# A change to a kernel

A Trainium2 kernel in raw Bass. Each change is traced through the code before it is run; then its result is given, and at the end why.

## The inputs

From the reference program:

~~~python
D_MODEL = 1024
BATCH = 1
SEQ = 512
DEPTH = 1
DEC_BATCH = 8
DEC_SEQ = 1
PAST_LEN = 512
PAGE_SIZE = 128
SSD_HEADS = 16
SSD_HEAD_DIM = 64
SSD_WIDTH = SSD_HEADS * SSD_HEAD_DIM
SSD_GROUPS = 2
SSD_STATE = 128
SSD_CONV = 4
SSD_CONV_DIM = SSD_WIDTH + 2 * SSD_GROUPS * SSD_STATE
SSD_CHUNK = 128
SC_WIDTH = 512
SC_CONV = 3
SB_HEADS = 8
SB_HEAD_DIM = 64
SB_WIDTH = SB_HEADS * SB_HEAD_DIM
SB_BLOCK = 128
SB_BIAS_INIT = -6.0
N_BRANCHES = 3
D_FF = 2816
EPS = 1e-6
IN_SPLITS = (N_BRANCHES * D_MODEL, SSD_WIDTH, SSD_CONV_DIM, SSD_HEADS,
             SC_WIDTH, SC_WIDTH, SC_WIDTH, SB_WIDTH, SB_WIDTH, SB_WIDTH)
IN_COLS = sum(IN_SPLITS)
kernel_name = "hybrid_ssd_shortconv_stickbreaking_macaron_step"
~~~

The reference program's inputs, by name, type and shape:

~~~text
x_prompt: float32 [1, 512, 1024]
x_sample: float32 [8, 1, 1024]
cache_sb_k: float32 [1, 40, 128, 8, 64]
cache_sb_v: float32 [1, 40, 128, 8, 64]
page_table: int32 [8, 4]
state_ssd: float32 [1, 8, 16, 64, 128]
state_ssd_conv: float32 [1, 8, 3, 1536]
state_sc_conv: float32 [1, 8, 2, 512]
ffn1_norm: float32 [1, 1024]
ffn1_w_gate: float32 [1, 1024, 2816]
ffn1_w_up: float32 [1, 1024, 2816]
ffn1_w_down: float32 [1, 2816, 1024]
mix_norm: float32 [1, 1024]
w_in: float32 [1, 1024, 8720]
gate_bias: float32 [1, 3072]
ssd_conv_w: float32 [1, 4, 1536]
ssd_conv_b: float32 [1, 1536]
ssd_dt_bias: float32 [1, 16]
ssd_a_log: float32 [1, 16]
ssd_d: float32 [1, 16]
ssd_norm: float32 [1, 1024]
sc_conv_w: float32 [1, 3, 512]
sb_q_norm: float32 [1, 64]
sb_k_norm: float32 [1, 64]
sb_logit_bias: float32 [1, 8]
w_proj_a: float32 [1, 1024, 1024]
w_proj_b: float32 [1, 512, 1024]
w_proj_c: float32 [1, 512, 1024]
w_out: float32 [1, 1024, 1024]
ffn2_norm: float32 [1, 1024]
ffn2_w_gate: float32 [1, 1024, 2816]
ffn2_w_up: float32 [1, 1024, 2816]
ffn2_w_down: float32 [1, 2816, 1024]
~~~

## The kernel

This version passes the check below. Parts that the changes do not touch are left out, as marked.

~~~python
from contextlib import ExitStack
import concourse.bass as bass
from concourse import mybir
F32 = mybir.dt.float32
F32R = mybir.dt.float32r
I32 = mybir.dt.int32
ALU = mybir.AluOpType
ACT = mybir.ActivationFunctionType
AX_X = mybir.AxisListType.X
ds = bass.ds
P = 128
D = 1024
NP = 512
NS = 8
T = NP + NS
HALF = T // 2
DT = D // P
# ... lines 18 to 20 left out
HD = 64
SB_HEADS = 8
SB_T = SB_HEADS * HD // P
PAGES = 4
SSD_HEADS = 16
SSD_T = SSD_HEADS * HD // P
GROUPS = 2
GT = SSD_T // GROUPS
CH = NP // P
XBC_T = SSD_T + 2 * GROUPS
SC_T = 4
# ... lines 32 to 45 left out
GATES = 3 * DT
G_PRE, G_K, G_V, G_POST = 2, NS, NS, 2
G_PREP = GATES - G_PRE - G_K - G_V - G_POST
G0_PREP = G_PRE + G_K
# ... lines 50 to 56 left out
U_GATE, O_GATE = U_ATT + 8 * SB_T, O_ATT + 8 * SB_T
# ... lines 58 to 71 left out
        self.sem, self.n = sem, n
    def now(self, i, k=0):
        return self.n * i + (self.n + k + 1)
    def before(self, i, k=0):
# ... lines 76 to 78 left out
        self.eng, self.sem, self.n, self.step = eng, sem, 0, 0
# ... lines 80 to 88 left out
def build(nc, ins, outs):
    ctx = ExitStack()
    with ctx:
        def sb(name, shape, dt=F32):
            return ctx.enter_context(nc.sbuf_tensor(name, shape, dt))
        def sem(name):
            return ctx.enter_context(nc.semaphore(name))
# ... lines 96 to 103 left out
        rstd = sb("rstd", [P, T])
# ... lines 105 to 111 left out
        after = sb("after", [P, P])
# ... lines 113 to 115 left out
        conv_w = sb("conv_w", [P, 5, XBC_T])
# ... lines 117 to 121 left out
        eps = sb("eps", [P, 1])
        one = sb("one", [P, 1])
        table = sb("table", [1, NS * PAGES], I32)
        ps = ctx.enter_context(nc.psum_tensor("ps", [P, 8, 512], F32))
        flat = ps[:, :, :].rearrange("p b c -> p (b c)")
        def plan(at, *tenants):
            made = []
            for name, shape, dt in tenants:
                size = 4
                for n in shape[1:]:
                    size *= n
                made.append(nc.alloc_sbuf_tensor_at(name, shape, dt, offset=arena_at + at))
                at += (size + 31) // 32 * 32
            assert at <= ARENA, (tenants[0][0], at, ARENA)
            return made + [at]
# ... lines 137 to 141 left out
        gates, end_gates = plan(after_x, ("gates", [P, GATE_SLOTS, T], F32))
        assert end_gates <= ARENA - 4 * T * 48
        zs, yc, yb, xb, qdec, dt_t, la_t, end_branch = plan(
            0, ("zs", [P, SSD_T, T], F32), ("yc", [P, SB_T, T], F32), ("yb", [P, SC_T, T], F32),
            ("xb", [P, XBC_T, 3 + T], F32), ("qdec", [P, SB_T, NS], F32), ("dt_t", [SSD_HEADS, T], F32),
            ("la_t", [SSD_HEADS, T], F32))
        ysq, ysum, _ = plan(4 * T * (SSD_T + SB_T + SC_T), ("ysq", [P, 2, T], F32), ("ysum", [P, GROUPS, T], F32))
        qr, kr, vr, qh, kh, v_tok, zb, lg, spl, strict, _ = plan(
# ... lines 150 to 152 left out
        pages, q_row, qb, zd, lgd, spd, end_sample = plan(
# ... lines 154 to 156 left out
        expand, _ = plan(end_sample - 4 * 3 * 256 - 4 * NS * 512, ("expand", [SSD_HEADS, SSD_T, P], F32))
        (bt, ct, dt_tok, la_tok, cs_tok, to_end, ch_dec, cs_t, sprev, scprev, cdec, ctmp, dtda, dtda_t, xdd, bc_row,
         _) = plan(
            end_sample, ("bt", [P, GROUPS, NP], F32), ("ct", [P, GROUPS, NP], F32),
            ("dt_tok", [P, CH, SSD_HEADS], F32), ("la_tok", [P, CH, SSD_HEADS], F32),
            ("cs_tok", [P, CH, SSD_HEADS], F32), ("to_end", [P, CH, SSD_HEADS], F32),
            ("ch_dec", [P, CH, SSD_HEADS], F32), ("cs_t", [SSD_HEADS, T], F32),
# ... lines 164 to 174 stand in the diff
        head_cs = la_t[:, 0:NP], dt_t[:, 0:NP]
        def x_tile(t):
            return xb[:, t, 0:NP]
        x_kept = nc.dram_tensor("x_kept", (P, DT, T), F32, kind="Internal").ap()
        bc_kept = nc.dram_tensor("bc_kept", (2 * GROUPS * NS, P), F32, kind="Internal").ap()
        q_kept = nc.dram_tensor("q_kept", (SB_T * NS, P), F32, kind="Internal").ap()
        gates_kept = nc.dram_tensor("gates_kept", (P, GATES, T), F32, kind="Internal").ap()
        row_e, row_s, row_l = sq[0:SSD_HEADS, :], sumsq[0:SSD_HEADS, :], cs_t[:, :]
        def acc(o):
            return ps[:, 2 * (o % 2):2 * (o % 2) + 2, 0:HALF]
        def halves(ap):
            return ap.rearrange("p (a b) -> p a b", a=2)
# ... lines 187 to 200 left out
        xg_ready = sem("xg_ready")
# ... lines 202 to 204 left out
        rms_ready = sem("rms_ready")
        rstd_ready = sem("rstd_ready")
        x_saved = sem("x_saved")
# ... lines 208 to 213 left out
        def signal(name, n):
            signals.append(Signal(sem(name), n))
            return signals[-1]
# ... lines 217 to 239 left out
        kq_ready = signal("kq_ready", SLOTS)
# ... lines 241 to 247 left out
        pvd_done = signal("pvd_done", SLOTS)
# ... lines 249 to 258 left out
        bc_landed = sem("bc_landed")
        prep_d = sem("prep_d")
        prep_a = sem("prep_a")
# ... lines 262 to 267 stand in the diff
        xs_turned = signal("xs_turned", 2)
        xd_ready = signal("xd_ready", 2)
        xde_ready = signal("xde_ready", 2)
        states_ready = signal("states_ready", 2)
        hin_ready = signal("hin_ready", 2)
        hfin_written = [sem("hfin_written0"), sem("hfin_written1")]
        head_cs_ready = signal("head_cs_ready", 4)
        cs_spread = signal("cs_spread", 4)
        seg_ready = signal("seg_ready", 4)
        decay_ready = signal("decay_ready", 4)
        ecs_ready = signal("ecs_ready", 4)
        csc_ready = signal("csc_ready", 4)
        g_ready = signal("g_ready", 4)
        y_summed = signal("y_summed", 2)
# ... lines 282 to 288 stand in the diff
        ysum_ready = sem("ysum_ready")
        ysum_spread = sem("ysum_spread")
        yroot_ready = sem("yroot_ready")
# ... lines 292 to 305 left out
        def load_unit(u0, step, src, kt):
            s = u0 % STAGES
            nc.sync.wait_ge(unit_split, u0 + 1 + step)
            nc.sync.dma_start(stage[:, s, 0:kt, :], src).then_inc(w_landed[s], 16)
# ... lines 310 to 346 left out
        def gates_stored(eng, count):
            for b in range(2):
                eng.wait_ge(gate_kept[b], 16 + 8 * count)
# ... lines 350 to 359 left out
        def branches_stored(eng):
            for written in state_written:
                eng.wait_ge(written, 16 * SC_T)
            eng.wait_ge(hfin_written[0], 16 * SSD_T)
# ... lines 364 to 368 left out
        def _(sp):
# ... lines 370 to 378 left out
            def ffn_loads(n, u_a, u_b):
# ... lines 380 to 385 left out
                with sp.Fori(0, 2) as i:
                    for j in range(12):
                        k0, kt = DOWN_K[j % 3]
# ... lines 389 to 396 stand in the diff
                    if j == 5:
                        sp.wait_ge(qk_normed.sem, qk_normed.now(t, 1))
                        sp.dma_start(outs["k_t"][:, ds(t, 1), :], kh[:, :].unsqueeze(1)).then_inc(kv_written, 16)
                        sp.dma_start(outs["v_t"][:, ds(t, 1), :], vr[:, :].unsqueeze(1)).then_inc(kv_written, 16)
# ... lines 401 to 427 left out
            sp.dma_start(sprev[:, :, :, :], ins["ssd_prev"]).then_inc(conv_in, 16)
            sp.dma_start(scprev[:, :, :, :], ins["sc_prev"]).then_inc(conv_in, 16)
# ... lines 430 to 442 left out
            def load_state(t):
# ... lines 444 to 447 left out
                sp.dma_start(state[:, k, :, :], state_ap(ins["state_ssd"], t)).then_inc(state_landed[k], 16)
            def load_bc(g):
                for k, dst in enumerate((bb, cbb)):
                    rows = bc_kept[(GROUPS * k + g) * NS:(GROUPS * k + g + 1) * NS, :]
                    sp.dma_start(dst[:, :, :].rearrange("p b n -> p (b n)"),
                                 rows.rearrange("b n -> (b n)").partition_broadcast(P)).then_inc(bc_landed, 16)
# ... lines 454 to 461 left out
            sp.dma_start(outs["ssd_conv_p"], xb[:, :, NP:NP + 3]).then_inc(out_written, 16)
            sp.dma_start(outs["ssd_conv_s"][:, :, 2, :], xb[:, :, 3 + NP:3 + T]).then_inc(out_written, 16)
            sp.wait_ge(conv_in, 32)
            sp.dma_start(outs["ssd_conv_s"][:, :, 0:2, :], sprev[:, :, 1:3, :]).then_inc(out_written, 16)
            sp.dma_start(outs["sc_conv_s"][:, :, 0, :], scprev[:, :, 1, :]).then_inc(out_written, 16)
            for t in range(SSD_T):
# ... lines 468 to 475 left out
                sp.dma_start(outs["ssd_p"][:, P * t:P * t + P], hin[:, CH, :]).then_inc(hfin_written[0], 16)
                sp.wait_ge(state_ready.sem, state_ready.now(0, t))
                sp.dma_start(state_ap(outs["ssd_s"], t), state[:, t % 2, :, :]).then_inc(state_written[t % 2], 16)
            wait_sctail(sp)
            sp.dma_start(outs["sc_conv_p"], sctail[:, :, 0:2]).then_inc(out_written, 16)
            sp.dma_start(outs["sc_conv_s"][:, :, 1, :], sctail[:, :, 2:2 + NS]).then_inc(out_written, 16)
# ... lines 482 to 487 left out
            sp.wait_ge(x_saved, 16)
            sp.dma_start(x[:, :, :], x_kept).then_inc(x_back, 16)
# ... lines 490 to 498 left out
        def _(act):
            link = Chain(act, act_step)
            act.sem_inc(unit_done, SPLITS)
            def square(n, k):
                if n:
                    act.wait_ge(xg_ready, n * DT + k + 1)
                else:
# ... lines 506 to 515 stand in the diff
                        m = j // 2
                        h = 2 * i + (2 * a + m)
# ... lines 518 to 524 stand in the diff
                            nc.scalar.activation(silu[:, :], silu[:, :], ACT.Silu).then_inc(silu_ready, 1)
                        else:
                            nc.scalar.activation(hid_hi[:, ds(h, 1), :], prod[:, :].unsqueeze(1), ACT.Copy
# ... lines 528 to 541 left out
            for name, tile in (("gate_b", gate_b[:, :]), ("conv_w", conv_w[:, :, :]), ("sc_w", sc_w[:, :, :]),
                               ("qk_g", qk_g[:, :]), ("ssd_cols", ssd_cols[:, :, :]), ("ssd_rows", ssd_rows[:, :]),
                               ("table", table[:, :])):
                act.dma_start(tile, ins[name]).then_inc(landed, 16)
            act.dma_start(sb_bias[:, :], ins["sb_bias"].partition_broadcast(P)).then_inc(landed, 16)
# ... lines 547 to 555 stand in the diff
                def rms_inverse(k, dst):
                    act.wait_ge(qk_summed.sem, qk_summed.now(t, k))
                    link(nc.scalar.activation(halves(dst), ps[:, 4 + 2 * k:6 + 2 * k, 0:HALF], ACT.Ln,
                                              bias=eps[:, 0:1], scale=1.0 / HD))
                    nc.scalar.activation(dst, dst, ACT.Exp, scale=-0.5).then_inc(qk_root.sem, 1)
                def softplus_log(e):
                    act.wait_ge(z_biased.sem, z_biased.now(t, e))
                    link(nc.scalar.activation(lg[:, e, :], zb[:, e, :], ACT.Abs))
                    link(nc.scalar.activation(lg[:, e, :], lg[:, e, :], ACT.Exp, scale=-1.0))
                    nc.scalar.activation(lg[:, e, :], lg[:, e, :], ACT.Ln, bias=one[:, 0:1]).then_inc(log_ready.sem, 1)
                def weights(e):
                    act.wait_ge(tail_taken.sem, tail_taken.now(t, e))
                    nc.scalar.activation(zb[:, e, :], zb[:, e, :], ACT.Exp).then_inc(w_exped.sem, 1)
# ... lines 569 to 598 left out
            link(nc.scalar.activation(lgd[:, :, :, :], lgd[:, :, :, :], ACT.Exp, scale=-1.0))
            nc.scalar.activation(lgd[:, :, :, :], lgd[:, :, :, :], ACT.Ln, bias=one[:, 0:1]).then_inc(lgd_ready, 1)
            act.wait_ge(prep_d, 1)
            link(nc.scalar.activation(row_e, dt_t[:, :], ACT.Abs))
            nc.scalar.activation(row_e, row_e, ACT.Exp, scale=-1.0).then_inc(prep_a, 1)
            nc.scalar.activation(ssd_rows[:, 1:2], ssd_rows[:, 1:2], ACT.Exp).then_inc(prep_a, 1)
            pass_gate(G0_PREP)
            act.wait_ge(prep_d, 2)
            nc.scalar.activation(row_l, row_s, ACT.Ln).then_inc(prep_a, 1)
            act.wait_ge(wd_raw, 1)
            nc.scalar.activation(zd[:, :, :, :], zd[:, :, :, :], ACT.Exp).then_inc(wd_ready, 1)
            pass_gate(G0_PREP + 1)
            act.wait_ge(prep_d, 3)
            nc.scalar.activation(dtda_t[:, 1, :], la_t[:, NP:T], ACT.Exp).then_inc(prep_a, 1)
            pass_gate(G0_PREP + 2)
            act.wait_ge(prep_d, 5)
            nc.scalar.activation(to_end[:, :, :], to_end[:, :, :], ACT.Exp).then_inc(prep_a, 1)
            nc.scalar.activation(ch_dec[:, :, :], flat[:, 7 * 512:7 * 512 + CH * SSD_HEADS].rearrange(
                "p (c h) -> p c h", c=CH), ACT.Exp).then_inc(prep_a, 1)
            pass_gate(G0_PREP + 3)
            for k in range(4):
# ... lines 620 to 626 stand in the diff
            def pick(t, e):
                h = 2 * t + e
                act.wait_ge(cs_spread.sem, cs_spread.now(0, h - 2))
                nc.scalar.activation(head_cs[e], cs_t[:, 0:NP], ACT.Copy, scale=ident[0:SSD_HEADS, h:h + 1]
                                     ).then_inc(head_cs_ready.sem, 1)
            def decays(t, e):
                act.wait_ge(seg_ready.sem, seg_ready.now(0, 2 * t + e))
                nc.scalar.activation(csc[:, e, :], ps[:, (6, 4)[e], :], ACT.Exp).then_inc(ecs_ready.sem, 1)
                nc.scalar.activation(gbuf[:, e, :], gbuf[:, e, :], ACT.Exp).then_inc(decay_ready.sem, 1)
            act.wait_ge(prep_d, 7)
            for e in range(2):
                pick(0, e)
            with act.Fori(0, NS // SLOTS) as i:
                for b in range(SLOTS):
                    pass_gate(G0_V + b, SLOTS * i)
                    act.wait_ge(conv_ready.sem, conv_ready.now(i, b))
                    nc.scalar.activation(xb[:, ds(SLOTS * i + b, 1), 0:NP], (sq, sumsq)[b % 2][:, 0:NP].unsqueeze(1),
# ... lines 644 to 650 left out
            for t in range(SSD_T):
# ... lines 652 to 656 left out
                if t < SSD_T - 1:
# ... lines 658 to 660 left out
                if t == GT:
                    act.wait_ge(out_written, 64)
                if t >= GT:
                    for n in range(2 * (t - GT), min(2 * (t - GT) + 2, SSD_T - 1)):
                        square_y(n)
            def split_y(first, src, n, tiles):
                act.wait_ge(yprod_ready, n + 1)
                nc.scalar.activation(y_hi[:, first:first + tiles, :], src, ACT.Copy).then_inc(yhi_ready, 1)
            post = (U_POST - (GATES - G_POST), O_POST - (GATES - G_POST))
            pass_gate(GATES - 2, first=post)
            square_y(SSD_T - 1)
# ... lines 672 to 682 stand in the diff
                slot = n % GATE_SLOTS
                act.wait_ge(gate_landed[slot], 16 * (n // GATE_SLOTS + 1))
                nc.scalar.activation(gates[:, slot, :], gates[:, slot, :], ACT.Sigmoid, bias=gate_b[:, column:column + 1]
                                     ).then_inc(gate_open, 1)
            for c in range(DT):
# ... lines 688 to 693 stand in the diff
            for c in range(DT):
                round_unit(U_MERGE_A + c + 1, 0, DT)
# ... lines 696 to 704 left out
        def _(dve):
# ... lines 706 to 708 left out
            nc.vector.memset(eps[:, :], EPS).then_inc(consts_set, 1)
# ... lines 710 to 714 left out
            def make_xg(c, n, count):
                nc.vector.tensor_scalar(xg_hi[:, c, :], x[:, c, :], norms[:, n, c:c + 1], None, ALU.mult
                                        ).then_inc(xg_hi_ready, 1)
                dve.wait_ge(xg_hi_ready, count + 1)
# ... lines 719 to 728 stand in the diff
                def turn(a, i):
                    for j in range(4):
                        m = j // 2
                        h = 2 * i + (2 * a + m)
# ... lines 733 to 739 stand in the diff
                        else:
                            dve.wait_ge(silu_ready, h + (1 + (n - 1) * FT))
                            link(nc.vector.tensor_tensor(silu[:, :], silu[:, :], rstd[:, :], ALU.mult))
                            wait_unit(dve, u, 4 * i)
                            nc.vector.tensor_tensor(halves(prod[:, :]), acc(o), halves(silu[:, :]), ALU.mult
                                                    ).then_inc(acc_read, 1)
                            dve.wait_ge(hid_hi_ready, h + (1 + (n - 1) * FT))
                            nc.vector.tensor_tensor(hid_lo[:, ds(h, 1), :], prod[:, :].unsqueeze(1),
# ... lines 748 to 754 left out
            def add_to_x(c, o, factor, n):
                nc.vector.scalar_tensor_tensor(halves(x[:, c, :]), acc(o), factor, halves(x[:, c, :]),
                                               ALU.mult, ALU.add).then_inc(acc_read, 1)
# ... lines 758 to 769 left out
                dve.wait_ge(x_landed[c], 16)
                make_xg(c, 0, c)
# ... lines 772 to 778 stand in the diff
            wait_unit(dve, U_DT)
            dve.wait_ge(x_saved, 16)
            nc.vector.tensor_tensor(halves(dt_t[:, :]), acc(O_DT)[0:SSD_HEADS], halves(rstd[0:SSD_HEADS, :]), ALU.mult
                                    ).then_inc(acc_read, 1)
            nc.vector.memset(xb[:, :, 0:3], 0.0)
            link(nc.vector.tensor_tensor(strict[:, :], upto[:, :], ident[:, :], ALU.subtract))
            with dve.Fori(0, SB_T) as t:
# ... lines 786 to 793 left out
                def take_x(j):
                    take(5 + j, xb[:, ds(3 * t + j, 1), 3:3 + T].rearrange("p o (a b) -> p (o a) b", a=2))
                def bias_z(e):
                    dve.wait_ge(scored.sem, scored.now(t, e))
                    nc.vector.tensor_scalar(zb[:, e, :], flat[:, 2048:2048 + SCORES],
                                            sb_bias[:, ds(2 * t + e, 1)], None, ALU.add).then_inc(z_biased.sem, 1)
# ... lines 800 to 857 left out
                nc.vector.tensor_copy(yc[:, ds(t, 1), 0:NP], ps[:, 7:8, :]).then_inc(yc_ready.sem, 1)
# ... lines 859 to 874 left out
            for g in range(G_PRE):
                pass_gate(g)
                for k in range(GROUPS):
                    conv((bt, ct)[g][:, k, :], SSD_T + GROUPS * g + k).then_inc(bc_conved, 1)
# ... lines 879 to 891 left out
            nc.vector.tensor_scalar(dt_t[:, :], dt_t[:, :], ssd_rows[:, 0:1], None, ALU.add).then_inc(prep_d, 1)
# ... lines 893 to 899 left out
            nc.vector.tensor_scalar(row_s, row_e, 1.0, None, ALU.add).then_inc(prep_d, 1)
            dve.wait_ge(prep_d, 2)
            link(nc.vector.scalar_tensor_tensor(la_t[:, :], row_s, -1.0, row_e, ALU.add, ALU.subtract))
            take_gate(U_GATE + G0_PREP, O_GATE + G0_PREP, G0_PREP)
# ... lines 904 to 908 left out
            link(nc.vector.reciprocal(row_s, row_s))
            link(nc.vector.tensor_tensor(la_t[:, :], la_t[:, :], row_s, ALU.mult))
            link(nc.vector.tensor_tensor(row_l, row_l, la_t[:, :], ALU.subtract))
            link(nc.vector.scalar_tensor_tensor(dt_t[:, :], dt_t[:, :], 0.0, row_l, ALU.max, ALU.add))
            nc.vector.tensor_copy(dtda_t[:, 0, :], dt_t[:, NP:T])
            nc.vector.tensor_scalar(la_t[:, :], dt_t[:, :], ssd_rows[:, 1:2], -1.0, ALU.mult, ALU.mult
                                    ).then_inc(prep_d, 1)
            pass_gate(G0_PREP + 1)
            dve.wait_ge(prep_p, 1)
            tok = "p (c h) -> p c h"
# ... lines 919 to 924 stand in the diff
                                    ALU.subtract).then_inc(prep_d, 1)
            pass_gate(G0_PREP + 3)
            dve.wait_ge(prep_p, 3)
# ... lines 928 to 943 stand in the diff
                link.loop(i, 3 * SLOTS)
                for b in range(SLOTS):
                    pass_gate(G0_V + b, SLOTS * i)
                    t = ds(SLOTS * i + b, 1)
                    conved = (sq, sumsq)[b % 2][:, 0:NP].unsqueeze(1)
# ... lines 949 to 952 left out
                    link(nc.vector.tensor_scalar(conved, xb[:, t, 0:NP], conv_w[:, 0, t], conv_w[:, 4, t], ALU.mult,
                                                 ALU.add))
                    for k in range(1, 4):
                        tap_ = nc.vector.scalar_tensor_tensor(conved, xb[:, t, k:k + NP], conv_w[:, k, t], conved,
                                                              ALU.mult, ALU.add)
# ... lines 958 to 962 left out
            nc.vector.memset(hin[:, 0, :], 0.0)
            nc.vector.memset(scx[:, 0:2], 0.0)
            pvd = ps[:, 7, 0:NS * SB_HEADS].rearrange("p (b t e) -> p e t b", b=NS, t=SB_T)
            for e in range(2):
                rows = slice(HD * e, HD * e + HD)
                nc.vector.tensor_copy(yc[rows, :, NP:T], pvd[rows, e]).then_inc(yc_sampled, 1)
# ... lines 969 to 978 left out
            dve.wait_ge(cb_ready, GROUPS)
# ... lines 980 to 987 left out
            def tile_states(t):
# ... lines 989 to 991 left out
                last = nc.vector.tensor_copy(hin[:, 1, :], ps[:, 5, 0:P])
                for c in range(1, CH):
                    link(last)
                    for e in range(2):
                        cols = slice(HD * e, HD * e + HD)
                        last = nc.vector.scalar_tensor_tensor(
                            hin[:, c + 1, cols], hin[:, c, cols], ch_dec[:, c, 2 * t + e:2 * t + e + 1],
                            ps[:, 5, P * c + HD * e:P * c + HD * e + HD], ALU.mult, ALU.add)
                last.then_inc(hin_ready.sem, 1)
            def head_seg(t, e):
                h = 2 * t + e
                dve.wait_ge(cs_spread.sem, cs_spread.now(0, h))
                for c in range(CH):
                    last = nc.vector.tensor_scalar(gbuf[:, e, P * c:P * c + P], ps[:, (6, 4)[e], P * c:P * c + P],
                                                   cs_tok[:, c, h:h + 1], 0.0, ALU.subtract, ALU.min)
                last.then_inc(seg_ready.sem, 1)
            def head_g(t, e):
                dve.wait_ge(decay_ready.sem, decay_ready.now(0, 2 * t + e))
                nc.vector.tensor_tensor(gbuf[:, e, :], gbuf[:, e, :], cb[:, t // GT, :], ALU.mult
                                        ).then_inc(g_ready.sem, 1)
            def tile_y(t):
                x_t = x_tile(t)
# ... lines 1014 to 1026 stand in the diff
                link(nc.vector.scalar_tensor_tensor(ydec[:, :], cdec[:, t, :], ssd_cols[:, 0, t:t + 1], ydec[:, :],
                                                    ALU.mult, ALU.add))
                nc.vector.tensor_tensor(zs[:, t, NP:T], zs[:, t, NP:T], ydec[:, :], ALU.mult
                                        ).then_inc(sample_done.sem, 1)
            def sc_unit(it, j):
                u, o = U_SSD + 3 * it + j, O_SSD + 3 * it + j
                wait_unit(dve, u)
                if j == 0:
                    scaled(halves(silu[:, :]), o).then_inc(acc_read, 1)
                    wait_output(dve, o)
                    link(nc.vector.tensor_tensor(silu[:, :], silu[:, :], rstd[:, :], ALU.mult))
                elif j == 1:
                    nc.vector.tensor_tensor(halves(scx[:, 2:2 + T]), acc(o), halves(silu[:, :]), ALU.mult
                                            ).then_inc(acc_read, 1)
                    wait_output(dve, o)
                    nc.vector.tensor_copy(sctail[:, it, :], scx[:, NP:2 + T]).then_inc(sc_tail_copied, 1)
                    link(nc.vector.tensor_scalar(prod[:, 0:NP], scx[:, 0:NP], sc_w[:, 0, it:it + 1], None, ALU.mult))
                    for n in range(1, 3):
                        link(nc.vector.scalar_tensor_tensor(prod[:, 0:NP], scx[:, n:n + NP], sc_w[:, n, it:it + 1],
                                                            prod[:, 0:NP], ALU.mult, ALU.add))
                    link(nc.vector.tensor_scalar(prod[:, NP:T], scx[:, 2 + NP:2 + T], sc_w[:, 2, it:it + 1], None,
                                                 ALU.mult))
                    for n in range(2):
                        link(nc.vector.scalar_tensor_tensor(prod[:, NP:T], scprev[:, it, n, :],
                                                            sc_w[:, n, it:it + 1], prod[:, NP:T], ALU.mult, ALU.add))
                    link(nc.vector.tensor_tensor(prod[:, :], prod[:, :], rstd[:, :], ALU.mult))
                else:
                    nc.vector.tensor_tensor(halves(yb[:, it, :]), acc(o), halves(prod[:, :]), ALU.mult
                                            ).then_inc(acc_read, 1)
            for t in range(SSD_T):
# ... lines 1057 to 1066 left out
                head_g(t, 0)
                head_g(t, 1)
                if t % 2:
# ... lines 1070 to 1076 stand in the diff
            tile_y(SSD_T - 1)
            sample_y(SSD_T - 1)
            def low_y(first, src, n, tiles):
                dve.wait_ge(yhi_ready, n + 1)
                nc.vector.tensor_tensor(y_lo[:, first:first + tiles, :], src,
                                        y_hi[:, first:first + tiles, :].bitcast(F32), ALU.subtract).then_inc(y_split, 1)
            post = (U_POST - (GATES - G_POST), O_POST - (GATES - G_POST))
            pass_gate(GATES - 2, first=post)
# ... lines 1085 to 1088 left out
            pass_gate(GATES - 1, first=post)
            gates_stored(dve, GATES)
            for c in range(DT):
                rest_unit(U_MERGE + c + 1, 0, DT)
                for n, (done, dst) in enumerate(((b_done, part[:, c, :]), (unit_done, silu[:, :]))):
                    dve.wait_ge(gate_open, 2 * c + n + 1)
                    dve.wait_ge(done, c + 1 if n == 0 else SPLITS + U_MERGE + c + 1)
                    nc.vector.tensor_tensor(halves(dst), acc(O_MERGE + n), halves(gates[:, (2 * c + n) % GATE_SLOTS, :]),
# ... lines 1097 to 1099 left out
                if c in (1, 3):
                    g = c // 2
                    dve.wait_ge(yroot_ready, g + 1)
# ... lines 1103 to 1109 left out
            for c in range(DT):
# ... lines 1111 to 1116 left out
                nc.vector.tensor_tensor(halves(total[:, :]), acc(O_MERGE_A + c),
                                        halves(gates[:, (2 * DT + c) % GATE_SLOTS, :]), ALU.mult).then_inc(acc_read, 1)
# ... lines 1119 to 1132 left out
        def _(pool):
# ... lines 1134 to 1142 left out
            def add_squares(n):
                for k in range(DT):
# ... lines 1145 to 1147 left out
                    else:
                        pool.wait_ge(sumsq_ready, n * DT + k)
                        nc.gpsimd.tensor_tensor(sumsq[:, :], sumsq[:, :], sq[:, :], ALU.add).then_inc(sumsq_ready, 1)
# ... lines 1151 to 1156 stand in the diff
                    pool.wait_ge(page_landed[b], 64 * i + 64)
                    tiles = pages[:, b, :, :].rearrange("p g (t f) -> p g t f", f=P)
                    query = qb[:, :, ds(SLOTS * i + b, 1), :].rearrange("p t o f -> p (o t) f")
                    nc.gpsimd.tensor_tensor(tiles, tiles, query.unsqueeze(1).broadcast_to([P, PAGES, SB_T, P]),
# ... lines 1161 to 1164 left out
            link(nc.gpsimd.affine_select(out=e2, in_=e2, compare_op=ALU.is_ge, fill=0.0, base=0,
                                         pattern=[[1, SSD_T * P]], channel_multiplier=-HD))
            nc.gpsimd.affine_select(out=e2, in_=e2, compare_op=ALU.is_ge, fill=0.0, base=HD - 1,
                                    pattern=[[-1, SSD_T * P]], channel_multiplier=HD).then_inc(expand_set, 1)
            pool.wait_ge(bc_row_ready, 1)
            pool.dma_start(bc_kept, bc_row[:, :]).then_inc(bc_row_kept, 16)
            def add_y(t):
                total = ysum[:, t // GT, :]
                pool.wait_ge(ysq_ready, t + 1)
                if t % GT == 0:
                    nc.gpsimd.tensor_copy(total, ysq[:, t % 2, :]).then_inc(ysum_ready, 1)
                else:
                    pool.wait_ge(ysum_ready, t)
# ... lines 1178 to 1184 stand in the diff
                nc.gpsimd.tensor_tensor(xde[:, :, :].rearrange("p c (h d) -> p c h d", h=2),
                                        xd[:, :, :].rearrange("p c (h d) -> p c h d", h=2),
                                        to_end[:, :, 2 * t:2 * t + 2].unsqueeze(3).broadcast_to([P, CH, 2, HD]),
                                        ALU.mult).then_inc(xde_ready.sem, 1)
                for e in range(2):
                    pool.wait_ge(ecs_ready.sem, ecs_ready.now(0, 2 * t + e))
                    nc.gpsimd.tensor_tensor(csc[:, e, :], csc[:, e, :], ct[:, t // GT, :], ALU.mult
                                            ).then_inc(csc_ready.sem, 1)
                k = t % 2
# ... lines 1194 to 1201 stand in the diff
                        add_y(n)
            def load_back(n):
                c = n // 2 if n < 2 * DT else n - 2 * DT
                g = (1 + n % 2) * DT + c if n < 2 * DT else c
                slot = n % GATE_SLOTS
                if n >= GATE_SLOTS:
# ... lines 1208 to 1216 stand in the diff
            add_squares(2)
        @block.tensor
        def _(pe):
            def stats(n):
                pe.wait_ge(sumsq_ready, DT * (n + 1))
                for h in range(2):
                    mm = nc.tensor.matmul(ps[:, 4 + h, 0:HALF], ones[:, :], sumsq[:, h * HALF:(h + 1) * HALF],
                                          start=True, stop=True)
                mm.then_inc(stats_ready, 1)
            def ffn(n, u_a, o_a, u_b, o_b):
                for j in range(4):
                    multiply_unit(u_a + j, 0, o_a + j, 0, DT, xg,
                                  ready=(lambda k: (xg_ready, 2 * (n - 1) * DT + k + 1)) if j == 0 else None)
# ... lines 1230 to 1308 left out
            def gate(g, step=0, first=(U_GATE, O_GATE)):
                multiply_unit(first[0] + g, step, first[1] + g, step, DT, xg)
            nc.tensor.transpose(ps[0:SB_T * NS, 4, 0:P], qdec[:, :, :].rearrange("p t b -> p (t b)"), ident[:, :]
                                ).then_inc(q_turned, 1)
            for g in range(G_PRE):
                gate(g)
            with pe.Fori(0, NS // SLOTS) as i:
# ... lines 1316 to 1321 stand in the diff
                for later in range(g, PAGES):
                    mm = nc.tensor.matmul(ps[:, 6, W8 * g:W8 * g + W8], (after if later == g else ones)[:, :],
                                          spd[:, later, :, :].rearrange("p b h -> p (b h)"), start=later == g,
# ... lines 1325 to 1331 stand in the diff
                    mm = nc.tensor.transpose(ps[:, bank, R * c:R * c + R], src[:, P * c:P * c + P], ident[0:R, 0:R])
            mm.then_inc(prep_p, 1)
            gate(G0_PREP + 2)
            pe.wait_ge(prep_d, 4)
# ... lines 1336 to 1339 left out
            gate(G0_PREP + 3)
            pe.wait_ge(prep_d, 5)
# ... lines 1342 to 1345 left out
            for t in range(SSD_T):
# ... lines 1347 to 1349 left out
            pe.wait_ge(prep_d, 7)
            pe.wait_ge(prep_a, 11)
            nc.tensor.transpose(ps[0:2 * GROUPS * NS, 4, 0:P], cdec[:, SSD_T:XBC_T, :].rearrange("p t b -> p (t b)"),
# ... lines 1353 to 1376 left out
            pe.wait_ge(b_tok_ready, GROUPS)
            pe.wait_ge(cb_ready, GROUPS)
# ... lines 1379 to 1419 left out
            pe.wait_ge(ysum_ready, SSD_T)
            for g in range(GROUPS):
# ... lines 1422 to 1424 left out
                mm.then_inc(ysum_spread, 1)
# ... lines 1426 to 1498 left out
~~~

## The check

Each version is built for the chip and then run in the instruction-level simulator with its race detector on. The run must end, and the outputs must be finite and agree with the reference within bounds. A version can fail by a data race, a semaphore race, a deadlock, NaN or inf, wrong values, a read of memory that it has not written, or a refusal by the build. The simulator fills memory that was never written with NaN and refuses most reads of bytes that still belong to an earlier tile.

## Change 1, to the kernel above

~~~diff
--- before.py
+++ after.py
@@ -164,11 +164,11 @@
             ("sprev", [P, XBC_T, 3, NS], F32), ("scprev", [P, SC_T, 2, NS], F32), ("cdec", [P, XBC_T, NS], F32),
             ("ctmp", [P, XBC_T, NS], F32), ("dtda", [P, SSD_T, 2, NS], F32), ("dtda_t", [SSD_HEADS, 2, NS], F32),
             ("xdd", [P, SSD_T, NS], F32), ("bc_row", [2 * GROUPS * NS, P], F32))
-        (b_tok, cb, xd, xde, hin, gbuf, csc, state, stmp, bb, cbb, ydec, scx, sctail, end_ssd) = plan(
+        (b_tok, cb, xd, xde, hin, gbuf, csc, state, stmp, outer, bb, cbb, ydec, scx, sctail, end_ssd) = plan(
             end_branch, ("b_tok", [P, GROUPS, CH, P], F32), ("cb", [P, GROUPS, NP], F32),
             ("xd", [P, CH, P], F32), ("xde", [P, CH, P], F32),
             ("hin", [P, CH + 1, P], F32), ("gbuf", [P, 2, NP], F32), ("csc", [P, 2, NP], F32),
-            ("state", [P, 2, NS, P], F32), ("stmp", [P, NS, P], F32), ("bb", [P, NS, P], F32),
+            ("state", [P, 2, NS, P], F32), ("stmp", [P, NS, P], F32), ("outer", [P, NS, P], F32), ("bb", [P, NS, P], F32),
             ("cbb", [P, NS, P], F32), ("ydec", [P, NS], F32), ("scx", [P, 2 + T], F32),
             ("sctail", [P, SC_T, 2 + NS], F32))
         assert end_ssd <= end_sample
@@ -262,6 +262,8 @@
         prep_p = sem("prep_p")
         conv_in = sem("conv_in")
         zs_ready = sem("zs_ready")
+        cdec_conved = sem("cdec_conved")
+        xdd_ready = sem("xdd_ready")
         ssd_written = sem("ssd_written")
         conv_ready = signal("conv_ready", SLOTS)
         xs_ready = signal("xs_ready", SLOTS)
@@ -282,7 +284,6 @@
         y_ready = signal("y_ready", 2)
         state_landed = [sem("state_landed0"), sem("state_landed1")]
         state_written = [sem("state_written0"), sem("state_written1")]
-        outer_ready = signal("outer_ready", 2)
         state_ready = signal("state_ready", 2)
         sample_done = signal("sample_done", 2)
         ysq_ready = sem("ysq_ready")
@@ -389,8 +390,6 @@
                         load_unit(u_b + j, 12 * i, wd[:, k0:k0 + kt, ds((i * 4 + j // 3) * P, P)], kt)
             ffn_loads(1, U_FFN1A, U_FFN1B)
             load_unit(U_DT, 0, w["w_in"][:, :, COL_DT:COL_DT + P], DT)
-            sp.wait_ge(xg_ready, 2 * DT)
-            sp.dma_start(x_kept, x[:, :, :]).then_inc(x_saved, 16)
             with sp.Fori(0, SB_T) as t:
                 for j in range(8):
                     load_unit(U_ATT + j, 8 * t, w["w_in"][:, :, ds(t * w_in_step[j] + w_in_att[j], P)], DT)
@@ -506,10 +505,13 @@
                     act.wait_ge(x_landed[k], 16)
                 act.wait_ge(sumsq_ready, n * DT + k)
                 nc.scalar.activation(sq[:, :], x[:, k, :], ACT.Square).then_inc(sq_ready, 1)
-            def root(n):
+            def inverse_rms(n):
+                act.preload_act_table_set("natural_log_exp_and_others")
                 act.wait_ge(stats_ready, n + 1)
-                nc.scalar.activation(halves(rstd[:, :]), ps[:, 4:6, 0:HALF], ACT.Sqrt, bias=eps[:, 0:1],
-                                     scale=1.0 / D).then_inc(rms_ready, 1)
+                nc.scalar.activation(halves(rstd[:, :]), ps[:, 4:6, 0:HALF], ACT.Ln, bias=eps[:, 0:1], scale=1.0 / D
+                                     ).then_inc(rms_ready, 1)
+                act.wait_ge(rms_ready, n + 1)
+                nc.scalar.activation(rstd[:, :], rstd[:, :], ACT.Exp, scale=-0.5).then_inc(rstd_ready, 1)
             def ffn_a(n, u_a, o_a):
                 def turn(a, i):
                     for j in range(4):
@@ -518,7 +520,7 @@
                         u, o = u_a + 4 * a + j, o_a + 4 * a + j
                         round_unit(u + 1, 4 * i, DT)
                         if a == 0 and j == 0:
-                            root(2 * (n - 1))
+                            inverse_rms(2 * (n - 1))
                             act.preload_act_table(ACT.Silu)
                         wait_output(act, o, 4 * i)
                         if j % 2 == 0:
@@ -547,9 +549,8 @@
             ffn_a(1, U_FFN1A, O_FFN1A)
             ffn_b(1, U_FFN1B)
             round_unit(U_ATT, 0, DT)
-            root(1)
+            inverse_rms(1)
             act.wait_ge(landed, 8 * 16)
-            act.preload_act_table_set("natural_log_exp_and_others")
             with act.Fori(0, SB_T) as t:
                 link.loop(t, 2 + 2 * 2)
                 up = 8 * t
@@ -620,7 +621,7 @@
                 part = (bt, ct)[k // 2][:, k % 2, :]
                 act.wait_ge(bc_conved, k + 1)
                 nc.scalar.activation(part, part, ACT.Silu).then_inc(prep_a, 1)
-            act.wait_ge(prep_d, 8)
+            act.wait_ge(cdec_conved, 1)
             nc.scalar.activation(cdec[:, :, :], cdec[:, :, :], ACT.Silu).then_inc(prep_a, 1)
             nc.scalar.activation(zs[:, :, :], zs[:, :, :], ACT.Silu).then_inc(zs_ready, 1)
             assert G_PREP == 4
@@ -672,11 +673,6 @@
             split_y(8, yb[:, :, :], 0, 4)
             split_y(12, yc[:, :, :], 1, 4)
             pass_gate(GATES - 1, first=post)
-            for g in range(GROUPS):
-                act.wait_ge(ysum_spread, g + 1)
-                link(nc.scalar.activation(halves(ysum[:, g, :]), ps[:, 4 + 2 * g:6 + 2 * g, 0:HALF], ACT.Ln,
-                                          bias=eps[:, 0:1], scale=1.0 / (GT * P)))
-                nc.scalar.activation(ysum[:, g, :], ysum[:, g, :], ACT.Exp, scale=-0.5).then_inc(yroot_ready, 1)
             def open_gate(n):
                 c = n // 2 if n < 2 * DT else n - 2 * DT
                 column = (1 + n % 2) * DT + c if n < 2 * DT else c
@@ -688,6 +684,13 @@
                 round_unit(U_MERGE + c + 1, 0, DT)
                 open_gate(2 * c)
                 open_gate(2 * c + 1)
+                if c == 0:
+                    act.preload_act_table_set("natural_log_exp_and_others")
+                    for g in range(GROUPS):
+                        act.wait_ge(ysum_spread, g + 1)
+                        link(nc.scalar.activation(halves(ysum[:, g, :]), ps[:, 4 + 2 * g:6 + 2 * g, 0:HALF], ACT.Ln,
+                                                  bias=eps[:, 0:1], scale=1.0 / (GT * P)))
+                        nc.scalar.activation(ysum[:, g, :], ysum[:, g, :], ACT.Exp, scale=-0.5).then_inc(yroot_ready, 1)
                 if c in (2, 4):
                     g = c // 2 - 1
                     split_y(GT * g, zs[:, GT * g:GT * g + GT, :], 2 + g, GT)
@@ -719,10 +722,6 @@
                 nc.vector.scalar_tensor_tensor(xg_lo[:, c, :], x[:, c, :], norms[:, n, c:c + 1],
                                                xg_hi[:, c, :].bitcast(F32), ALU.mult, ALU.subtract
                                                ).then_inc(xg_ready, 1)
-            def invert_rms(n):
-                dve.wait_ge(rms_ready, n + 1)
-                nc.vector.reciprocal(rstd[:, :], rstd[:, :]).then_inc(rstd_ready, 1)
-                dve.wait_ge(rstd_ready, n + 1)
             def scaled(dst, o):
                 return nc.vector.tensor_tensor(dst, acc(o), halves(rstd[:, :]), ALU.mult)
             def ffn_a(n, u_a, o_a):
@@ -733,7 +732,7 @@
                         u, o = u_a + 4 * a + j, o_a + 4 * a + j
                         rest_unit(u + 1, 4 * i, DT)
                         if a == 0 and j == 0:
-                            invert_rms(2 * (n - 1))
+                            dve.wait_ge(rstd_ready, 2 * n - 1)
                         if j % 2 == 0:
                             wait_unit(dve, u, 4 * i)
                             scaled(halves(silu[:, :]), o).then_inc(acc_read, 1)
@@ -772,7 +771,7 @@
             ffn_a(1, U_FFN1A, O_FFN1A)
             ffn_b(1, U_FFN1B, O_FFN1B)
             rest_unit(U_ATT, 0, DT)
-            invert_rms(1)
+            dve.wait_ge(rstd_ready, 2)
             dve.wait_ge(landed, 8 * 16)
             dve.wait_ge(consts_set, CONSTS)
             link(nc.vector.tensor_scalar(qk_g[:, 0:1], qk_g[:, 0:1], HD ** -0.5, None, ALU.mult))
@@ -919,6 +918,14 @@
             nc.vector.tensor_copy(dt_tok[:, :, :], ps[:, 4, 0:CH * R].rearrange(tok, c=CH))
             nc.vector.tensor_copy(la_tok[:, :, :], ps[:, 5, 0:CH * R].rearrange(tok, c=CH)).then_inc(prep_d, 1)
             pass_gate(G0_PREP + 2)
+            dve.wait_ge(conv_in, 32)
+            def tap(k):
+                return conv_w[:, k, :].unsqueeze(2).broadcast_to([P, XBC_T, NS])
+            link(nc.vector.tensor_tensor(cdec[:, :, :], sprev[:, :, 0, :], tap(0), ALU.mult))
+            for src, k in ((sprev[:, :, 1, :], 1), (sprev[:, :, 2, :], 2), (xb[:, :, 3 + NP:3 + T], 3)):
+                link(nc.vector.tensor_tensor(ctmp[:, :, :], src, tap(k), ALU.mult))
+                link(nc.vector.tensor_tensor(cdec[:, :, :], cdec[:, :, :], ctmp[:, :, :], ALU.add))
+            nc.vector.tensor_tensor(cdec[:, :, :], cdec[:, :, :], tap(4), ALU.add).then_inc(cdec_conved, 1)
             dve.wait_ge(prep_p, 2)
             link(nc.vector.tensor_copy(cs_tok[:, :, :], ps[:, 6, 0:CH * R].rearrange(tok, c=CH)))
             nc.vector.tensor_tensor(to_end[:, :, :], ps[:, 7, 0:CH * R].rearrange(tok, c=CH), cs_tok[:, :, :],
@@ -928,16 +935,9 @@
             nc.vector.tensor_copy(cs_t[:, 0:NP], ps[0:R, 4, :]).then_inc(prep_d, 1)
             nc.vector.tensor_copy(dtda[:, :, :, :], ps[:, 5, 0:SSD_T * 2 * NS].rearrange(
                 "p (t k b) -> p t k b", t=SSD_T, k=2)).then_inc(prep_d, 1)
-            dve.wait_ge(conv_in, 32)
-            def tap(k):
-                return conv_w[:, k, :].unsqueeze(2).broadcast_to([P, XBC_T, NS])
-            link(nc.vector.tensor_tensor(cdec[:, :, :], sprev[:, :, 0, :], tap(0), ALU.mult))
-            for src, k in ((sprev[:, :, 1, :], 1), (sprev[:, :, 2, :], 2), (xb[:, :, 3 + NP:3 + T], 3)):
-                link(nc.vector.tensor_tensor(ctmp[:, :, :], src, tap(k), ALU.mult))
-                link(nc.vector.tensor_tensor(cdec[:, :, :], cdec[:, :, :], ctmp[:, :, :], ALU.add))
-            nc.vector.tensor_tensor(cdec[:, :, :], cdec[:, :, :], tap(4), ALU.add).then_inc(prep_d, 1)
             dve.wait_ge(prep_a, 11)
-            link(nc.vector.tensor_tensor(xdd[:, :, :], cdec[:, 0:SSD_T, :], dtda[:, :, 0, :], ALU.mult))
+            dve.wait_ge(prep_d, 7)
+            nc.vector.tensor_tensor(xdd[:, :, :], cdec[:, 0:SSD_T, :], dtda[:, :, 0, :], ALU.mult).then_inc(xdd_ready, 1)
             dve.wait_ge(bc_turned, 1)
             nc.vector.tensor_copy(bc_row[:, :], ps[0:2 * GROUPS * NS, 4, 0:P]).then_inc(bc_row_ready, 1)
             with dve.Fori(0, NS // SLOTS) as i:
@@ -1014,13 +1014,9 @@
                 dve.wait_ge(y_summed.sem, y_summed.now(0, t))
                 link(nc.vector.scalar_tensor_tensor(x_t, x_t, ssd_cols[:, 0, t:t + 1], ps[:, 7, :], ALU.mult, ALU.add))
                 nc.vector.tensor_tensor(zs[:, t, 0:NP], zs[:, t, 0:NP], x_t, ALU.mult).then_inc(y_ready.sem, 1)
-            def sample_outer(t):
+            def sample_y(t):
                 if t % GT == 0:
                     dve.wait_ge(bc_landed, 32 * (t // GT + 1))
-                nc.vector.tensor_tensor(stmp[:, :, :], bb[:, :, :],
-                                        xdd[:, t, :].unsqueeze(2).broadcast_to([P, NS, P]), ALU.mult
-                                        ).then_inc(outer_ready.sem, 1)
-            def sample_y(t):
                 dve.wait_ge(state_ready.sem, state_ready.now(0, t))
                 link(nc.vector.tensor_tensor(stmp[:, :, :], state[:, t % 2, :, :], cbb[:, :, :], ALU.mult))
                 link(nc.vector.tensor_reduce(ydec[:, :], stmp[:, :, :], AX_X, ALU.add))
@@ -1070,7 +1066,6 @@
                     rest_unit(u + 2, 0, DT)
                 if t:
                     sample_y(t - 1)
-                sample_outer(t)
                 sc_unit(it, t % 2)
                 rest_unit(u + (1, 3)[t % 2], 0, DT)
             sc_unit(SC_T - 1, 2)
@@ -1151,6 +1146,8 @@
             add_squares(0)
             pool.wait_ge(stats_ready, 1)
             add_squares(1)
+            pool.wait_ge(xg_ready, 2 * DT)
+            pool.dma_start(x_kept, x[:, :, :]).then_inc(x_saved, 16)
             pool.wait_ge(qb_landed, 16)
             with pool.Fori(0, NS // SLOTS) as i:
                 for b in range(SLOTS):
@@ -1178,7 +1175,8 @@
                     nc.gpsimd.tensor_tensor(total, total, ysq[:, t % 2, :], ALU.add).then_inc(ysum_ready, 1)
             pool.wait_ge(pvd_done.sem, pvd_done.now(NS // SLOTS - 1, SLOTS - 1))
             pool.wait_ge(prep_a, 11)
-            pool.wait_ge(prep_d, 8)
+            pool.wait_ge(prep_d, 7)
+            pool.wait_ge(xdd_ready, 1)
             for t in range(SSD_T):
                 pool.wait_ge(xd_ready.sem, xd_ready.now(0, t))
                 pool.wait_ge(states_ready.sem, states_ready.now(0, t - 1))
@@ -1194,8 +1192,11 @@
                 pool.wait_ge(state_landed[k], 16 * (t // 2 + 1))
                 link(nc.gpsimd.tensor_tensor(state[:, k, :, :], state[:, k, :, :],
                                              dtda[:, t, 1, :].unsqueeze(2).broadcast_to([P, NS, P]), ALU.mult))
-                pool.wait_ge(outer_ready.sem, outer_ready.now(0, t))
-                nc.gpsimd.tensor_tensor(state[:, k, :, :], state[:, k, :, :], stmp[:, :, :], ALU.add
+                if t % GT == 0:
+                    pool.wait_ge(bc_landed, 32 * (t // GT + 1))
+                link(nc.gpsimd.tensor_tensor(outer[:, :, :], bb[:, :, :],
+                                             xdd[:, t, :].unsqueeze(2).broadcast_to([P, NS, P]), ALU.mult))
+                nc.gpsimd.tensor_tensor(state[:, k, :, :], state[:, k, :, :], outer[:, :, :], ALU.add
                                         ).then_inc(state_ready.sem, 1)
                 if t >= GT:
                     for n in range(2 * (t - GT), 2 * (t - GT) + 2):
@@ -1208,9 +1209,10 @@
                     wait_output(pool, O_MERGE + n - GATE_SLOTS)
                 pool.dma_start(gates[:, slot, :], gates_kept[:, g, :]).then_inc(gate_landed[slot], 16)
             pool.wait_ge(y_split, 2)
-            gates_stored(pool, GATES)
+            gates_stored(pool, GATES - G_POST)
             for n in range(GATE_SLOTS):
                 load_back(n)
+            gates_stored(pool, GATES)
             for n in range(GATE_SLOTS, GATES):
                 load_back(n)
             pool.wait_ge(y_split, 4)
@@ -1316,6 +1318,7 @@
                 for b in range(SLOTS):
                     gate(G_PRE + b, SLOTS * i)
             gate(G0_PREP)
+            gate(G0_PREP + 1)
             pe.wait_ge(spd_ready, 1)
             W8 = NS * SB_HEADS
             for g in range(PAGES):
@@ -1325,7 +1328,6 @@
                                           stop=later == PAGES - 1)
             mm.then_inc(taild_ready, 1)
             R = SSD_HEADS
-            gate(G0_PREP + 1)
             pe.wait_ge(prep_d, 3)
             for c in range(CH):
                 for bank, src in ((4, dt_t), (5, la_t)):
~~~

### Trace

1. Hunks in order.
- a: new tile `outer` [P,8,128] fp32 in the plan at `end_branch`; `bb`, `cbb`, `ydec`, `scx`, `sctail` move up by 4096 bytes.
- b, c: semaphores `cdec_conved` and `xdd_ready` added, `outer_ready` removed.
- d: the `x_kept` store leaves SP.
- e, f, g: ACT forms `rstd` by Ln then Exp and increments `rms_ready` and `rstd_ready`; table preloads move.
- h: the Silu on `cdec` awaits `cdec_conved`.
- i, j: the `ysum` root (banks 4 to 7) moves into the merge loop at c == 0.
- k, l, m: DVE `invert_rms` becomes waits on `rstd_ready`.
- n, o: the `cdec` convolution moves earlier on DVE; `xdd` gains `prep_d >= 7` and `xdd_ready`.
- p, q: `sample_outer` removed; its `bc_landed` wait goes to `sample_y`.
- r: the `x_kept` store is issued by Pool.
- s, t: Pool awaits `prep_d >= 7` and `xdd_ready`, and forms `outer` itself.
- u: Pool's `gates_stored` is split into 22, then 24.
- v, w: PE's `gate(G0_PREP + 1)` moves ahead of `spd_ready`.

2. Space. `outer` adds 8·128·4 = 4096 bytes under `assert end_ssd <= end_sample`. The plan sums to: `b_tok` 4096, `cb` 4096, `xd` 2048, `xde` 2048, `hin` 2560, `gbuf` 4096, `csc` 4096, `state` 8192, `stmp` 4096, `outer` 4096, `bb` 4096, `cbb` 4096, `ydec` 32, `scx` 2112, `sctail` 160, total 49920. The shapes that fix `end_sample` (lines 154 to 156) are left out. From line 157, the region holds at least 3072 + 16384 bytes plus `pages`; each slot of `pages` is 4·512·4 = 8192, so at SLOTS = 4 that gives 52224 without `q_row`. SLOTS is not printed, so the assert stays open.

3. Shifted tenants. `expand` begins at `end_sample - 19456`, at least 32768 past `end_branch` for SLOTS = 4. `bb` moves from 35328 to 39424 and `cbb` to 43520. `sctail` moves from 45664 to 49760. Could a shifted tile now land on live sample-phase data? The waits ahead of `load_bc` (lines 454 to 461) are left out. Pool writes `outer` only after `pvd_done.now(last)`, `prep_d >= 7` and `xdd_ready`, which follow the users of `qb`, `zd` and `expand`.

4. `rstd`. ACT Ln writes it and increments `rms_ready`; `act.wait_ge(rms_ready, n + 1)` orders the Exp behind it. The indices are n = 0, 1, 2 in program order. DVE waits for `2 * n - 1` = 1 (first FFN), 2, then 3 (second FFN), matching the old `n + 1`. exp(-0.5·ln v) = v^-0.5, the same value and the same form as `rms_inverse`. The first writer was ACT before, so the ordering against earlier DVE readers is unchanged.

5. `x_kept`. Pool issues it after `add_squares(1)` and `xg_ready >= 16`. Each `make_xg(c)` reads `x[:, c]` after `add_to_x`, so at 16 all eight tiles are final. DVE keeps `dve.wait_ge(x_saved, 16)` before writing `dt_t` and `xb`. Does any earlier instruction overwrite `x`? ACT writes the branch tiles only behind DVE results in the printed lines. SP loses its `xg_ready` wait, and its following lines are `load_unit`, guarded by `unit_split`. Same dtype on both sides, so the GpSimd DMA is legal.

6. `prep_d` count. Increments: 1 `dt_t` add, 2 `row_s`, 3 `la_t`, 4 `la_tok`, 5 `to_end`, 6 `cs_t`, 7 `dtda`; the old eighth was `cdec`. The printed waits on 8 (ACT, Pool) are both changed. `dve.wait_ge(prep_d, 7)` replaces the links that formerly stood between the `dtda` copy and the `xdd` read.

7. Moved convolution. It reads `sprev` after `conv_in >= 32`, `conv_w` after `landed`, and `xb[:, :, 515:523]`, written by DVE in the attention loop with linked instructions since. `cdec` and `ctmp` sit beyond `end_sample`. ACT's Silu on `cdec` no longer implies `prep_d >= 7`. `prep_a` 11 is still that Silu (2+1+1+2+4+1), and PE, DVE and Pool each wait for 7 on their own. The neighbouring `zs` Silu touches nothing in the prep chain. `pick` keeps `act.wait_ge(prep_d, 7)`.

8. `outer` and `stmp`. Pool per tile t: linked multiply into `outer`, then the add reads it and increments `state_ready`. Is the write at t+1 ordered after that read at t? Between them stands the linked `state` multiply of t+1, whose completion is awaited. Both accesses use the same partitions, and the Trainium skill, GPSIMD Engine Reference, says each core serves its own 16 partitions and begins the next instruction only after its share of the last. `stmp` is now DVE only: the reduce of t-1 is linked before the write at t.

9. `bb` reload. At t = 0 Pool waits for `bc_landed >= 32`, at t = 4 for 64; each `load_bc` adds 2·16. Is `load_bc(1)` ordered after Pool's read of `bb` at t = 3? That read is linked before `state_ready` for t = 3, which SP awaits in its loop and `sample_y(3)` awaits before reading `cbb`. The reload must already follow `sample_y(3)` because of `cbb`; its wait (lines 468 to 475) is left out. A leftover `outer_ready` there would break the build, and none is printed. `sample_y(4)` now carries the wait for 64 before reading `cbb`.

10. PE order. `gate(11)` now precedes the tail matmul. DVE takes gate 10 after `prep_d` 2 and passes gate 11 after `prep_d` 3. Does gate 11 need anything behind `taild_ready`? ACT's `pass_gate(G0_PREP)` comes before `act.wait_ge(wd_raw, 1)`, and `pass_gate(G0_PREP + 1)` after it. If `pass_gate(g)` splits unit g+1, as `round_unit(u + 1, ...)` does elsewhere, gate 11 needs only the earlier call, and `acc` parity means it needs gate 9 read. The bodies are left out. Gates write banks 0 to 3 and the tail bank 6, so there is no bank overlap.

11. `gates_stored(pool, 22)` waits for 16 + 176 = 192 on each `gate_kept[b]`, a multiple of 16; for 24 it is 208. The first `load_back(n)` read g = 8, 16, 9, 17, …; gates 22 and 23 come at n = 13 and 15, after the second wait if GATE_SLOTS ≤ 13. The assert bounds `gates` loosely and the constant is not printed. Could the store of gate 22 meet the wait for 192? Which buffer the two last stores read, and whether `gates` slots overlap it, lies in lines 310 to 346. One semaphore per staging buffer with DVE reuse behind the earlier store would order them; `y_split >= 2` follows DVE's `pass_gate(GATES - 2)`. This stays partly open.

12. `ysum` root at c == 0. PE's `ysum_spread` precedes the merge matmuls and needs only `ysum_ready`. ACT first waits on `gate_landed`, which needs `y_split >= 2` and 22 stores, none dependent on `yroot_ready`. DVE waits for `yroot_ready` at c = 1 and 3, after ACT's c = 0. Merge accumulators use banks 0 to 3, so banks 4 to 7 hold their sums. The following `open_gate(2)` is a Sigmoid; by the Trainium skill, ScalarE: Activation LUTs, the back end places a table load before any activation needing one.

13. Weighing. No printed line yields a certain fault. Possible ones, in order met: the space assert (build), the earlier gate 11 (deadlock), and the early `load_back` or `bb` reload (race). The riskiest new access is Pool's read of `bb` and `xdd`, closed by `pool.wait_ge(bc_landed, 32 * (t // GT + 1))` and `pool.wait_ge(xdd_ready, 1)`. The version is expected to pass.

Verdict before the run: it passes the check (chance of passing: 62 in 100).

### Result

The version passed the check.

## Why change 1 passed

A near version failed with a data race:

~~~text
RaceCondition: Single-core race (core 0)
READ(dtda_96) without proper synchronization with prior op WRITE(dtda_96) which is DVE instruction #435, but this READ is only synchronized with DVE instructions through #433.
Prior Instruction I-3327 : DVE TensorCopy out=[dt.float32@dtda_96_set:[[128, 128], [1, 128]]] in=[dt.float32@ps_set+2560:[[4096, 128], [1, 128]]]  update:S[prep_d]++1
Current Instruction I-3329 : DVE TensorTensor wait:S[prep_a]>=11 out=[dt.float32@xdd_98_set:[[64, 128], [1, 64]]] in=[dt.float32@cdec_94_set:[[96, 128], [1, 64]], dt.float32@dtda_96_set:[[128, 128], [16, 8], [1, 8]]] op=AluOpType.mult  update:S[xdd_ready]++1
~~~

From that version to this one:

~~~diff
--- before.py
+++ after.py
@@ -937,4 +937,5 @@
                 "p (t k b) -> p t k b", t=SSD_T, k=2)).then_inc(prep_d, 1)
             dve.wait_ge(prep_a, 11)
+            dve.wait_ge(prep_d, 7)
             nc.vector.tensor_tensor(xdd[:, :, :], cdec[:, 0:SSD_T, :], dtda[:, :, 0, :], ALU.mult).then_inc(xdd_ready, 1)
             dve.wait_ge(bc_turned, 1)
~~~

Moving the `cdec` convolution earlier removed the linked DVE instructions that used to stand between the `dtda` copy and the `xdd` multiply. The two are now consecutive DVE instructions, and the multiply reads `dtda[:, :, 0, :]`, which the copy has just written.

The rule comes from the Trainium skill, "VectorE: DVE Perf Modes": consecutive DVE instructions without a semaphore do not make a read-after-write safe, and stale reads were measured on trn2.

The closing line is `dve.wait_ge(prep_d, 7)`. By the code, `prep_d` is incremented by the `dt_t` add, `row_s`, `la_t`, `la_tok`, `to_end`, `cs_t` and the `dtda` copy, so 7 is that copy's completion.

The near version lacks exactly this line. Its message names I-3327, the copy into `dtda` that increments `prep_d`, and I-3329, the multiply into `xdd` that waits only on `prep_a >= 11`. That count ends at ACT's Silu on `cdec`. The Silu used to await `prep_d >= 8` and so covered the copy; it now awaits `cdec_conved`, raised before the copy. The reported synchronisation reaches DVE #433, two before the copy at #435, so it stops short of the `cs_t` copy and the `dtda` copy. Which instruction #433 is cannot be read from the printed lines, because DVE's `pass_gate(G0_PREP + 3)`, whose body is left out, stands between the `to_end` subtract and the `cs_t` copy.

The pass is a simulator result; behaviour on a chip is not run.

The trace in hindsight. The forecast was right. Step 6 decided it: seven `prep_d` increments, and `dve.wait_ge(prep_d, 7)` replacing the links between the `dtda` copy and the `xdd` read. Step 7 added that the `cdec` Silu no longer implies 7. Step 13 ranked Pool's read of `bb` and `xdd` as riskiest, while the near run failed at step 6's pair.

Steps 2 and 3 rested on a guessed SLOTS = 4 and unprinted shapes; steps 9, 10 and 11 rested on left-out lines. The result settles, for the build and simulator, the `end_ssd <= end_sample` assert, the earlier gate 11, the `bb` reload and the early `load_back`.

To carry over. When a block of linked DVE instructions is moved, or a consumer's wait is switched to a new semaphore, check the instructions left adjacent: a DVE read of what the previous DVE instruction wrote needs a wait or an explicit drain that covers the writer's completion.
